# A change to a kernel

A Trainium2 kernel in raw Bass. Each change is traced through the code before it is run; then its result is given, and at the end why.

## The inputs

From the reference program:

~~~python
D_MODEL = 1024
BATCH = 1
SEQ = 512
DEPTH = 1
DEC_BATCH = 8
DEC_SEQ = 1
PAST_LEN = 4096
PAGE_SIZE = 128
D_A = D_MODEL
H_A = 8
DK_A = D_A // H_A
DV_A = D_A // H_A
D_B = D_MODEL
P_B = 64
H_B = D_B // P_B
N_STATE = 128
G_B = 2
CONV_W = 4
D_CONV_A = 2 * D_A
D_CONV_B = D_B + 2 * G_B * N_STATE
D_MIX = D_A + D_B
SPLIT_SIZES = (D_A, D_A, D_A, D_A, H_A, H_A, D_B, D_CONV_B, H_B)
D_PROJ = sum(SPLIT_SIZES)
CHUNK = 128
PEER_HEADS = 8
N_KEYS = 128
N_EXPERTS = N_KEYS * N_KEYS
D_KEY = 256
PEER_TOPK = 16
PEER_BLOCK = 256
EPS = 1e-6
kernel_name = 'hymba_mlstm_ssd_peer_step'
~~~

The reference program's inputs, by name, type and shape:

~~~text
x_prompt: float32 [1, 512, 1024]
x_sample: float32 [8, 1, 1024]
c_prompt: float32 [1, 1024]
c_sample: float32 [8, 1024]
state_mlstm_c: float32 [1, 8, 8, 128, 128]
state_mlstm_n: float32 [1, 8, 8, 128]
state_mlstm_m: float32 [1, 8, 8]
state_mlstm_conv: float32 [1, 8, 3, 2048]
state_ssm: float32 [1, 8, 16, 64, 128]
state_ssm_conv: float32 [1, 8, 3, 1536]
w_ada: float32 [1, 1024, 6144]
b_ada: float32 [1, 6144]
norm1_g: float32 [1, 1024]
norm2_g: float32 [1, 1024]
w_in: float32 [1, 1024, 6688]
mlstm_gate_b: float32 [1, 2, 8]
conv_a_w: float32 [1, 4, 2048]
conv_a_b: float32 [1, 2048]
mlstm_norm_g: float32 [1, 1024]
conv_b_w: float32 [1, 4, 1536]
conv_b_b: float32 [1, 1536]
dt_bias: float32 [1, 16]
a_log: float32 [1, 16]
d_skip: float32 [1, 16]
ssm_norm_g: float32 [1, 1024]
w_out: float32 [1, 2048, 1024]
peer_w_query: float32 [1, 1024, 2048]
peer_sub_keys: float32 [1, 2, 128, 128]
peer_u: float32 [1, 16384, 1024]
peer_v: float32 [1, 16384, 1024]
final_norm_g: float32 [1024]
~~~

## The kernel

This version passes the check below. Parts that the changes do not touch are left out, as marked.

~~~python
from contextlib import ExitStack
import concourse.bass as bass
from concourse import mybir
F32 = mybir.dt.float32
F32R = mybir.dt.float32r
BF16 = mybir.dt.bfloat16
U32 = mybir.dt.uint32
ALU = mybir.AluOpType
ACT = mybir.ActivationFunctionType
AX_X = mybir.AxisListType.X
P = 128
D = 1024
KD = D // P
T = 512
B = 8
N = T + B
HN = N // 2
L = 128
NC = T // L
# ... lines 20 to 28 left out
NKEY = 128
# ... lines 30 to 56 left out
class Area:
    def __init__(self, nc, ctx, name, size):
        self.nc, self.name, self.views = nc, name, 0
        self.offset = -(-nc.sbuf_base // 32) * 32
        ctx.enter_context(nc.sbuf_tensor(name, [P, size], F32))
def carve(area, at, shape, dt=F32):
    area.views += 1
    t = area.nc.alloc_sbuf_tensor_at(f"{area.name}_{area.views}", list(shape), dt, offset=area.offset + 4 * at)
    return t[tuple(slice(0, n) for n in shape)]
def halves(t):
    return t.rearrange("p (a n) -> p a n", a=2)
def bcast(ap, dim, n):
    return ap.unsqueeze(dim).to_broadcast(ap.shape[:dim] + (n,) + ap.shape[dim:])
class Modulation:
    GROUPS = 4
    def __init__(self, nc, S, cols):
        self.nc, self.S, self.cols = nc, S, cols
# ... lines 74 to 80 left out
    def turn(self, bank, rows):
        for m in range(self.cols // P):
            mm = self.nc.tensor.matmul(bank[:, 9 * m:9 * m + 9], rows[:, m * P:(m + 1) * P], self.S.sum9[:, :], start=True, stop=True)
        return mm
    def keep(self, bank, first, n):
        at = slice(first, first + n)
        return self.nc.vector.tensor_tensor(self.S.mod[:, at, :], bank[:, 0:9 * n].rearrange("p (c s) -> p c s", s=9),
                                            bcast(self.S.vec[:, V_BADA + first:V_BADA + first + n], 2, 9), ALU.add)
class Setup:
# ... lines 90 to 93 left out
        self.nc, self.A, self.S, self.XH, self.XL, self.x_dram = nc, A, S, XH, XL, x_dram
# ... lines 95 to 137 left out
        for tile, at, src in self.loads:
# ... lines 139 to 145 left out
        A, S = self.A, self.S
# ... lines 147 to 150 left out
        for at, col, n in ((0, IG0, 8), (32, IG0 + 8, 8), (64, DT0, 16)):
# ... lines 152 to 158 left out
        nc, S = self.nc, self.S
# ... lines 160 to 169 left out
        nc, S, ps, V = self.nc, self.S, self.ps, self.nc.vector
# ... lines 171 to 219 left out
        nc, S, A = self.nc, self.S, self.nc.scalar.activation
# ... lines 221 to 237 left out
        S, A = self.S, self.nc.scalar.activation
# ... lines 239 to 245 left out
    def keep_gates(self, act, own):
        act.wait_ge(self.gated, 1)
        for h in range(2):
            last = self.nc.scalar.activation(self.S.gate[:, h * HN:(h + 1) * HN], self.gate[h][0:96, 0:HN], ACT.Copy)
        own(last)
    def tensor(self, pe):
        nc, S, ps = self.nc, self.S, self.ps
# ... lines 253 to 274 left out
        def turn(i):
            pe.wait_ge(self.mrows_out, i + 1)
            self.M.turn(self.mod_bank[:, 36 * i:36 * i + 36], self.mrows[i % 2]).then_inc(self.mturned, 1)
# ... lines 278 to 290 left out
class Gates:
    def __init__(self, nc, S, R, O, ctx, spare, tail, banks):
        sem = ctx.sem
        self.nc, self.S, self.R, self.O, self.at = nc, S, R, O, 0
# ... lines 295 to 323 left out
        for at in (0, 32):
# ... lines 325 to 328 left out
        nc, S, R = self.nc, self.S, self.R
# ... lines 330 to 340 left out
    def scalar(self, act, own, part):
        nc, S, R = self.nc, self.S, self.R
# ... lines 343 to 355 left out
        elif part == 2:
            act.wait_ge(self.rowed, 2)
            for t in (self.row["inter"], self.row["w"], self.row["em"], self.rw, self.re, self.va, self.vb[:, 0:12]):
                last = A(t, t, ACT.Exp, scale=-1.0)
# ... lines 360 to 364 left out
    def vector(self, dve, own, part):
        S, R, v = self.S, self.R, self.nc.vector
# ... lines 367 to 391 left out
        elif part == 3:
            for c in range(NC):
                at = slice(c * L, (c + 1) * L)
                last = slice((c + 1) * L - 1, (c + 1) * L)
# ... lines 396 to 434 left out
class Ssd:
# ... lines 436 to 439 left out
        self.nc, self.S, self.R, self.O, self.z_in = nc, S, R, O, z_in
# ... lines 441 to 454 left out
        self.a, self.cb, self.py, self.px = banks
# ... lines 456 to 459 left out
        nc, S, m, HG = self.nc, self.S, self.m, self.HG
# ... lines 461 to 534 left out
        S, m, V, HG = self.S, self.m, self.nc.vector, self.HG
# ... lines 536 to 566 left out
    def exponents(self, dve, s, h):
        S, m = self.S, self.m
# ... lines 569 to 572 left out
        for c in range(NC):
            last = self.nc.vector.scalar_tensor_tensor(out=self.X[n % 2][:, c, :], in0=self.cb[:, c * L:(c + 1) * L], scalar=S.cols[:, c, 4, n:n + 1],
# ... lines 575 to 591 left out
        S, m, V, HG = self.S, self.m, self.nc.vector, self.HG
# ... lines 593 to 609 left out
def front_phase(nc, A, S, R, O, XH, XL, x_dram):
# ... lines 611 to 625 left out
    before = lambda n, act: sum(1 for i in range(n) if on_act[i] == act)
# ... lines 627 to 631 left out
    with Phase(nc) as ctx:
        sb = lambda n, s, d=F32: ctx.enter_context(nc.sbuf_tensor(f"{n}_in", s, d))
        wb = [sb(f"wb{i}", [P, KD, cols]) for i in range(2)]
        wH = [sb(f"wH{i}", [P, KD, P], F32R) for i in range(2)]
        wL = [sb(f"wL{i}", [P, KD, P], F32R) for i in range(2)]
        y = sb("y", [P, 2, T])
        ps = [ctx.enter_context(nc.psum_tensor(f"ps{i}_in", [P, 2, 512], F32)) for i in range(2)]
        banks = [ctx.enter_context(nc.psum_tensor(f"bank{i}_in", [P, 512], F32)) for i in range(4)]
        w_in = [ctx.sem(f"w_in{i}_in") for i in range(2)]
        high, low, product, by_act, by_dve, own_s, convd, used = (ctx.sem(f"{n}_in") for n in ("high", "low", "product", "by_act", "by_dve", "dve_own", "convd", "used"))
        X = Ssd(nc, S, R, O, ctx, 0, banks, by_act)
# ... lines 643 to 671 left out
        def _(act):
            own = Chain(act, G.act_own)
            def move_high(n):
                if n % per == 0:
                    act.wait_ge(w_in[n // per % 2], 16 * (n // (2 * per) + 1))
                if n >= 2:
                    act.wait_ge(product, n - 1)
                nc.scalar.activation(wH[n % 2][:, :, :], wb[n // per % 2][:, :, n % per * P:(n % per + 1) * P], ACT.Identity).then_inc(high, 1)
# ... lines 680 to 719 left out
        def _(pool):
            B0.pool(pool)
            for n in range(len(chunks)):
                pool.wait_ge(high, n + 1)
                nc.gpsimd.tensor_tensor(wL[n % 2][:, :, :], wb[n // per % 2][:, :, n % per * P:(n % per + 1) * P], wH[n % 2][:, :, :].bitcast(F32),
                                        ALU.subtract).then_inc(low, 1)
# ... lines 726 to 740 left out
        def _(pe):
            B0.tensor(pe)
            pe.wait_ge(low, 1)
# ... lines 744 to 754 left out
            for n in range(1, len(chunks)):
                pe.wait_ge(low, n + 1)
# ... lines 757 to 777 left out
        def _(dve):
            V = nc.vector
            own = Chain(dve, own_s)
            def conv(n, slot, raw, taps, stride, bias):
# ... lines 782 to 791 left out
                for j in (2, 1, 0):
                    d = 3 - j
                    last = V.scalar_tensor_tensor(out=yc[:, d:T], in0=x[:, 0:T - d], scalar=tap(j), in1=yc[:, d:T], op0=ALU.mult, op1=ALU.add)
                    if j:
                        own(last)
                last.then_inc(convd, 1)
# ... lines 798 to 816 left out
def mlstm_phase(nc, A, S, R, O):
    with Phase(nc) as ctx:
        sem = ctx.sem
        sb = lambda n, s: ctx.enter_context(nc.sbuf_tensor(n, s, F32))
# ... lines 821 to 824 left out
        X = [sb(f"x_ml{i}", [P, NC, L]) for i in range(2)]
# ... lines 826 to 830 left out
        bank = lambda n: ctx.enter_context(nc.psum_tensor(n, [P, 512], F32))
# ... lines 832 to 858 left out
        def _(pe):
# ... lines 860 to 888 left out
            def mod_turn(c):
                pe.wait_ge(mrows_out, c + 1)
                M.turn(pm[:, 9 * c:9 * c + 9], mrows[c % 2]).then_inc(mturned, 1)
# ... lines 892 to 938 left out
        def _(act):
            own = Chain(act, act_own)
            def keys_values(h):
# ... lines 942 to 945 left out
                for c in range(NC):
                    last = nc.scalar.activation(kw[h % 2][:, c, :], trk[:, c * L:(c + 1) * L], ACT.Copy, scale=col(c, 2, h))
                last.then_inc(kv_ready, 1)
# ... lines 949 to 951 left out
            def modulation(c):
# ... lines 953 to 955 left out
                nc.scalar.activation(mrows[c % 2][:, :], row_bank, ACT.Copy).then_inc(mrows_out, 1)
            def high(h):
                act.wait_ge(hmoved, h + 1)
                nc.scalar.activation(prompt(R.aH, h), S.proj[:, NQ + h, 0:T], ACT.Copy).then_inc(a_high, 1)
# ... lines 960 to 968 left out
            def tail_row(g):
# ... lines 970 to 972 left out
                nc.scalar.activation(tail[g], tail_bank[g % 4][0:11, :], ACT.Copy).then_inc(rowed, 1)
# ... lines 974 to 976 left out
            for h in range(H_A):
# ... lines 978 to 980 left out
                for c in range(NC):
                    n = NC * h + c
                    if c:
# ... lines 984 to 986 left out
                        nc.scalar.activation(ti[n % 2][:, :], st[n % 2][:, 130:130 + V1], ACT.Copy, scale=col(c, 1, h)).then_inc(scaled_i, 1)
# ... lines 988 to 996 left out
                if h >= 6:
                    act.wait_ge(turned, H_A)
                    for k in range(4 * (h - 6), 4 * (h - 6) + 4):
                        nc.scalar.activation(prompt(R.zH, k), S.proj[:, NZ + k, 0:T], ACT.Copy).then_inc(z_high, 1)
# ... lines 1001 to 1008 left out
            for v in range(2):
                nc.scalar.activation(R.wH[v], R.raw[0][:, :, v * P:(v + 1) * P].rearrange("p (a b) n -> p a b n", a=2), ACT.Copy).then_inc(w_high, 1)
# ... lines 1011 to 1016 left out
        def _(pool):
            own = Chain(pool, conv_own)
            v = nc.gpsimd
            def scale(f):
                pool.wait_ge(factor, f // 2 + 1)
                v.tensor_tensor(head(f), head(f), bcast(var[:, :, f], 2, P), ALU.mult).then_inc(normed, 1)
            def low(h):
                pool.wait_ge(a_high, h + 1)
                v.tensor_tensor(prompt(R.aL, h), S.proj[:, NQ + h, 0:T], prompt(R.aH, h).bitcast(F32), ALU.subtract).then_inc(a_low, 1)
# ... lines 1026 to 1038 left out
            for k in range(4):
                pool.wait_ge(z_high, k + 1)
                v.tensor_tensor(prompt(R.zL, k), S.proj[:, NZ + k, 0:T], prompt(R.zH, k).bitcast(F32), ALU.subtract).then_inc(z_low, 1)
            scale(4)
            scale(5)
            for k in range(4, KD):
                pool.wait_ge(z_high, k + 1)
                v.tensor_tensor(prompt(R.zL, k), S.proj[:, NZ + k, 0:T], prompt(R.zH, k).bitcast(F32), ALU.subtract).then_inc(z_low, 1)
# ... lines 1047 to 1058 left out
        def _(dve):
            own = Chain(dve, dve_own)
            V = nc.vector
            for i in range(2):
                last = V.memset(va[i][:, :, P:V1], 1.0)
            last.then_inc(ones_set, 1)
            V.memset(row_bank, 0.0).then_inc(cleared, 1)
            def exponents(h):
# ... lines 1067 to 1069 left out
                for c in range(NC):
                    last = V.scalar_tensor_tensor(out=X[h % 2][:, c, :], in0=mb[:, c * L:(c + 1) * L], scalar=col(c, 0, h),
                                                  in1=S.far[:, :], op0=ALU.subtract, op1=ALU.max)
                last.then_inc(xs, 1)
# ... lines 1074 to 1076 left out
            def denominators(g):
                dve.wait_ge(num_ready, NC * (2 * g + 2))
                last = num[:, :, 2 * g:2 * g + 2, P]
# ... lines 1080 to 1082 left out
            def centre(f):
                own(V.reduce_sum(mean[:, :, f], head(f), AX_X))
                own(V.tensor_scalar(mean[:, :, f], mean[:, :, f], 1.0 / P, None, ALU.mult))
                V.tensor_tensor(head(f), head(f), bcast(mean[:, :, f], 2, P), ALU.subtract).then_inc(centred, 1)
# ... lines 1087 to 1174 left out
def out_phase(nc, A, S, R, O, x_dram):
    SQ, BUFS = 2, 4
# ... lines 1177 to 1189 left out
    with Phase(nc) as ctx:
        sem = ctx.sem
        sb = lambda n, s, d=F32: ctx.enter_context(nc.sbuf_tensor(n, s, d))
        raw, wH, wL = R.raw, R.wH, R.wL
# ... lines 1194 to 1209 left out
        pv = [ctx.enter_context(nc.psum_tensor(f"pv{i}_sm", [P, 2, 512], F32)) for i in range(2)]
# ... lines 1211 to 1215 left out
        e = {n: sem(n + "_out") for n in ("high", "low", "product", "evicted", "homes", "x_in", "z_sq", "z_sum", "z_scaled", "z_rooted", "samples", "s_product", "s_rows", "s_turned",
# ... lines 1217 to 1230 left out
        def _(sp):
            def load_w(w):
                if 3 <= w < 10:
                    sp.wait_ge(e["low"], 2 * (w - 2))
# ... lines 1235 to 1268 left out
        def _(pool):
            def move_low(v):
                pool.wait_ge(e["high"], v - 1)
                blocked = lambda t: t.rearrange("p (a b) n -> p a b n", a=2)
                nc.gpsimd.tensor_tensor(wL[v % 2], blocked(raw[v // 2 % 2][:, :, v % 2 * P:(v % 2 + 1) * P]), wH[v % 2].bitcast(F32), ALU.subtract).then_inc(e["low"], 1)
            def decay(u):
# ... lines 1275 to 1279 left out
                for b in range(SQ):
                    s = SQ * (u % NU) + b
                    factor = ba[:, :, 4 + s] if u < NU else dec[:, :, s]
                    last = nc.gpsimd.tensor_tensor(st[u % BUFS][:, b], st[u % BUFS][:, b], bcast(factor, 2, P), ALU.mult)
                last.then_inc(m["decayed"], 1)
# ... lines 1285 to 1296 left out
        def _(pe):
# ... lines 1298 to 1302 left out
            def products(t):
# ... lines 1304 to 1306 left out
                if t % 2 == 0:
                    if v >= 2:
                        pe.wait_ge(e["low"], v - 1)
# ... lines 1310 to 1377 left out
        def _(act):
            own = Chain(act, m["act_own"])
            copy = lambda out, x: nc.scalar.activation(out, x, ACT.Copy)
            def move_high(v):
                if v >= 4:
                    act.wait_ge(w_in[v // 2 % 2], 16 * (v // 4))
                act.wait_ge(e["product"], v - 1)
                copy(wH[v % 2], raw[v // 2 % 2][:, :, v % 2 * P:(v % 2 + 1) * P].rearrange("p (a b) n -> p a b n", a=2)).then_inc(e["high"], 1)
# ... lines 1386 to 1421 left out
        def _(dve):
# ... lines 1423 to 1436 left out
            V.tensor_tensor(brow[32:32 + B, :], ph[0:B, :], brow[0:B, :].bitcast(F32), ALU.subtract).then_inc(m["rows"], 1)
# ... lines 1438 to 1442 left out
            def gather():
                for a in range(2):
# ... lines 1445 to 1447 left out
                    last = V.tensor_copy(dsk[ps], bb[ps, a::2, 20])
                last.then_inc(m["gathered"], 1)
# ... lines 1450 to 1457 left out
            def heads(s):
# ... lines 1459 to 1461 left out
                for h in range(H_A):
                    last = V.scalar_tensor_tensor(out=st[u][:, b, h, :], in0=pv[s % 2][:, h // 4, h % 4 * P:h % 4 * P + P], scalar=wk[:, s, h:h + 1],
                                                  in1=st[u][:, b, h, :], op0=ALU.mult, op1=ALU.add)
                last.then_inc(m["read"], 1)
# ... lines 1466 to 1468 left out
            def ssd(s):
# ... lines 1470 to 1472 left out
                for c in range(KD):
                    g = c // 4
                    last = V.scalar_tensor_tensor(out=st[u][:, b, c, :], in0=pv[s % 2][:, 0, g * P:(g + 1) * P], scalar=xd[:, c, s:s + 1],
                                                  in1=st[u][:, b, c, :], op0=ALU.mult, op1=ALU.add)
                own(last)
                for c in range(KD):
                    g = c // 4
                    last = V.tensor_tensor_reduce(out=junk[:, c, :], in0=pv[s % 2][:, 0, 256 + g * P:256 + (g + 1) * P], in1=st[u][:, b, c, :],
                                                  scale=1.0, scalar=0.0, op0=ALU.mult, op1=ALU.add, accum_out=yv[:, c, s:s + 1])
                own(last)
                dve.sem_inc(m["read"], 1)
# ... lines 1484 to 1544 left out
LOW = -3.0e38
TB = 32
NTB = T // TB
JG = 4
NG = NKEY // JG
UNITS = NKEY
def query_phase(nc, A, S, XH, XL, hT, qry, PH_, PL_, buffers, sample_rows, first):
# ... lines 1552 to 1556 left out
    with Phase(nc) as ctx:
        sb = lambda n, s: ctx.enter_context(nc.sbuf_tensor(f"{n}_query", s, F32))
# ... lines 1559 to 1561 left out
        wH = [carve(buffers, 4096 + 1024 * i, (P, KD, P), F32R) for i in range(2)]
# ... lines 1563 to 1566 left out
        ps = [ctx.enter_context(nc.psum_tensor(f"ps{i}_query", [P, 2, 512], F32)) for i in range(2)]
# ... lines 1568 to 1570 left out
        q = {n: sem(n + "_query") for n in ("high", "low", "product", "evicted", "shuffled", "scaled_dve", "scaled_pool", "gains", "x_high", "shifted", "x_low", "s_sq", "s_sum", "s_scaled",
# ... lines 1572 to 1576 left out
        def _(sp):
            for p in range(1, CHUNKS // per):
                if p >= 3:
                    sp.wait_ge(q["low"], per * (p - 1))
# ... lines 1581 to 1593 left out
        def _(pool):
            def move_low(n):
                pool.wait_ge(q["high"], n + 1)
                nc.gpsimd.tensor_tensor(wL[n % 2], raw(n), wH[n % 2].bitcast(F32), ALU.subtract).then_inc(q["low"], 1)
# ... lines 1598 to 1604 left out
        def _(act):
            own = Chain(act, q["act_own"])
            A_ = nc.scalar.activation
            def move_high(n):
                p = n // per
                if p and n % per == 0:
                    act.wait_ge(w_in[p % 2], 16 * ((p + 1) // 2))
                if n >= 2:
                    act.wait_ge(q["product"], n - 1)
                A_(wH[n % 2], raw(n), ACT.Copy).then_inc(q["high"], 1)
# ... lines 1615 to 1628 left out
            A_(XH[:, :, T:N], sample, ACT.Copy).then_inc(q["s_high"], 1)
            for n in range(2, CHUNKS):
                move_high(n)
                if n == 3:
                    act.wait_ge(q["s_turned"], 1)
                    A_(halves(rows[:, :]), pt[0:B, :, :], ACT.Copy).then_inc(q["s_row"], 1)
        @block.tensor
        def _(pe):
# ... lines 1637 to 1640 left out
            for n, h in [(0, 0), (1, 0), (0, 1), (1, 1)] + [(n, h) for n in range(2, CHUNKS) for h in range(2)]:
                if h == 0:
                    pe.wait_ge(q["low"], n + 1)
# ... lines 1644 to 1661 left out
        def _(dve):
# ... lines 1663 to 1665 left out
            for k in range(KD):
                if k not in BY_POOL:
                    V.tensor_tensor(hT[:, k, 0:T], S.xT[:, k, 0:T], S.rb[:, 0:T], ALU.mult).then_inc(q["scaled_dve"], 1)
                    if k == 0:
                        own(V.tensor_scalar(S.gs[:, :, :], S.mod[:, 32:32 + KD, :], 1.0, None, ALU.add))
                        V.tensor_tensor(S.gs[:, :, :], S.gs[:, :, :], bcast(S.vec[:, V_N2:V_N2 + KD], 2, 9), ALU.mult).then_inc(q["gains"], 1)
# ... lines 1672 to 1679 left out
            for k in range(KD):
# ... lines 1681 to 1683 left out
                V.tensor_tensor(XL[:, k, 0:T], hT[:, k, 0:T], XH[:, k, 0:T].bitcast(F32), ALU.subtract).then_inc(q["x_low"], 1)
# ... lines 1685 to 1690 left out
            V.tensor_tensor(XL[:, :, T:N], sample, XH[:, :, T:N].bitcast(F32), ALU.subtract).then_inc(q["s_low"], 1)
# ... lines 1692 to 1694 left out
WORK = 15360
class TopK:
    def __init__(self, nc, S, work, at, rows, H):
        self.nc, self.S, self.H, self.rows, self.end = nc, S, H, rows, at
# ... lines 1699 to 1711 left out
    def part(self, work, a, b=None, dt=F32):
# ... lines 1713 to 1716 left out
    def best_of(self, own, half, values, work, top, idx, lists):
        V = self.nc.vector
        at = slice(8 * half, 8 * half + 8)
        src = work if half else values
        for l in lists:
            last = V.max(top[:, l, at], src[:, l, :])
        own(last)
        for l in lists:
            last = V.max_index(idx[:, l, at], top[:, l, at], src[:, l, :])
            if not half:
                last = V.match_replace(work[:, l, :], top[:, l, at], src[:, l, :], LOW)
# ... lines 1728 to 1732 left out
        V, n, H = self.nc.vector, self.rows, self.H
# ... lines 1734 to 1750 left out
    def half_of(self, part):
        n = self.H * TOPK // 2
        return slice(0, 2 * n) if part is None else slice(part * n, (part + 1) * n)
    def find(self, part=None):
        at = self.half_of(part)
        n = at.stop - at.start
        return self.nc.vector.tensor_tensor(self.hit[:, at, :], bcast(self.posf.rearrange("p h k -> p (h k)")[:, at], 2, NCAND),
                                            bcast(self.S.iota[0:self.rows, 0:NCAND], 1, n), ALU.is_equal)
    def pick(self, engine, h):
        k = slice(h * TOPK, (h + 1) * TOPK)
        return engine.tensor_tensor(self.hit[:, k, :], self.hit[:, k, :], bcast(self.cidx[:, h, :], 1, TOPK), ALU.mult)
    def shift(self, own):
        V = self.nc.vector
        own(V.tensor_copy(self.sum, self.best[:, :, 0]))
        return V.tensor_tensor(self.best, self.best, bcast(self.sum, 2, TOPK), ALU.subtract)
    def gates(self, own, out):
        V = self.nc.vector
        own(V.reduce_sum(self.sum, self.best, AX_X))
        own(V.reciprocal(self.sum, self.sum))
        own(V.tensor_tensor(out.rearrange("p (h k) -> p h k", h=self.H), self.best, bcast(self.sum, 2, TOPK), ALU.mult))
    def numbers(self, own, part=None):
        at = self.half_of(part)
        own(self.nc.vector.reduce_sum(self.ei[:, at], self.hit[:, at, :], AX_X))
    def experts(self, own, row, column):
        V = self.nc.vector
# ... lines 1776 to 1780 left out
class Hidden:
    def __init__(self, nc, A, S, ctx, pa, hidden_dram):
        sb = lambda n, s, d=F32: ctx.enter_context(nc.sbuf_tensor(f"{n}_hid", s, d))
        self.nc, self.S, self.dram, self.pa = nc, S, hidden_dram, pa
# ... lines 1785 to 1791 stand in the diff
        self.stored = [ctx.sem(f"ge_stored{i}") for i in range(2)]
        self.turned, self.high, self.low, self.hidden, self.gelued = (ctx.sem(f"{n}_hid") for n in ("turned", "high", "low", "hidden", "gelued"))
    def load(self, sp, p):
# ... lines 1795 to 1798 left out
    def turn(self, dve, u):
        p = u // 2
        if u % 2 == 0:
            dve.wait_ge(self.u_in[p % 2], 64 * (p // 2 + 1))
        if u >= 2:
            dve.wait_ge(self.low, u - 1)
        self.nc.vector.transpose(self.ut[:, u % 2].rearrange("p k (b r) -> p b k r", b=4),
# ... lines 1806 to 1826 stand in the diff
        if u % 2 == 0 and p >= 2:
            act.wait_ge(self.stored[p % 2], 16 * (p // 2))
        act.wait_ge(self.hidden, u + 1)
        self.nc.scalar.activation(self.ge[p % 2][:, u % 2, :], self.pa[u % 2][:, :], ACT.Gelu).then_inc(self.gelued, 1)
# ... lines 1831 to 1833 left out
def quads_by_unit():
    counts = [0] * UNITS
# ... lines 1836 to 1840 left out
    for u in range(69, 69 + 4 * extra, 4):
        counts[u] += 1
    first = [sum(counts[:u]) for u in range(UNITS + 1)]
# ... lines 1844 to 1850 stand in the diff
    POOL_PICKS = 6
    LISTS = {1: range(0, 2), 3: range(2, 4), 4: range(4, 7), 5: range(7, 10), 6: range(10, 13), 7: range(13, 16)}
    PER_BLOCK = TB // 4
    with Phase(nc) as ctx:
# ... lines 1855 to 1857 left out
        quad = [b.rearrange("p (a n) -> p a n", n=P) for b in bank]
        H = Hidden(nc, A, S, ctx, bank[6:8], hidden_dram)
        work, sc = S.work, S.area
        K = TopK(nc, S, work, 0, P, PH)
# ... lines 1862 to 1869 stand in the diff
        rows = [carve(work, D * i, (P, D)) for i in range(4)]
        us, xs = rows[0:2], rows[2:4]
        ef, dot, act_s, w_s = (ctx.enter_context(nc.sbuf_tensor(f"{n}_sm2", [P, B], F32)) for n in ("ef", "dot", "act", "w"))
# ... lines 1873 to 1876 left out
        yrow = carve(work, 4096, (B, D))
        gain_row = carve(work, 12288, (P, KD, P))
        sq = [carve(work, 13312 + 512 * i, (P, T)) for i in range(2)]
        sq_sum = carve(work, 14336, (P, T))
        out = [carve(work, D * t, (P, KD, P)) for t in range(NC)]
        vs = [carve(work, 2048 * i, (P, 2, D)) for i in range(2)]
        flat = lambda t: t[:, :, :].rearrange("p a b -> p (a b)")
        vH = [carve(work, 4096, (P, JG, D), F32R), flat(S.pH).rearrange("p (a b) -> p a b", b=D)]
# ... lines 1885 to 1895 stand in the diff
        e = {n: sem(n + "_end") for n in ("gain_in", "finished", "residual", "squared", "added", "summed", "scaled", "rooted", "turned", "ready", "y_out", "act_own",
                                          "s_sq", "s_sum", "s_scaled", "s_rooted", "s_y", "s_turned", "s_row", "s_out")}
        block = ctx.enter_context(nc.Block())
# ... lines 1899 to 1902 left out
        def _(sp):
            sp.dma_start(keys, A["peer_sub_keys"][0].rearrange("j k d -> k j d")).then_inc(keys_in, 16)
            def load_v(i, o, s, q):
                sp.wait_ge(v_low, 2 * JG * i + (2 * JG * o + JG * s + 2 * q + 2))
                sp.dma_start(vs[q], vv[:, bass.ds(8 * i + (8 * o + 4 * s + 2 * q), 2), :]).then_inc(v_in[q], 16)
            def load_weights(i, o, s):
                sp.wait_ge(w_low, 2 * JG * i + (2 * JG * o + JG * (s + 1)))
# ... lines 1910 to 1913 left out
            for p in range(UNITS // 2):
# ... lines 1915 to 1928 left out
            sp.wait_ge(H.turned, UNITS)
            for b in range(2):
                sp.wait_ge(H.stored[b], 16 * (UNITS // 4))
            load_weights(0, 0, 1)
            load_v(0, 0, 1, 1)
            sp.wait_ge(m["multiplied"], T // 4)
# ... lines 1935 to 1940 left out
            for t in range(NC):
                sp.wait_ge(e["ready"], t + 1)
                sp.dma_start(O["y_p"][0, t * L:(t + 1) * L, :], out[t].rearrange("p k n -> p (k n)")).then_inc(e["y_out"], 16)
            sp.wait_ge(e["y_out"], 16 * NC)
        @block.gpsimd
        def _(pool):
# ... lines 1947 to 1955 left out
            def value_low(i, o, s, j):
                pool.wait_ge(v_high, 2 * JG * i + (2 * JG * o + JG * s + j + 1))
                nc.gpsimd.tensor_tensor(vL[s][:, j, :], vs[j // 2][:, j % 2, :], vH[s][:, j, :].bitcast(F32), ALU.subtract).then_inc(v_low, 1)
            H.move_low(pool, 0)
            for u in range(UNITS):
                if u + 1 < UNITS:
# ... lines 1962 to 1969 left out
                if 1 <= i <= NC and r < 2:
                    if r == 0:
                        pool.wait_ge(m["hit"], 2 * i)
# ... lines 1973 to 1982 stand in the diff
                    gather_u(1)
                if 83 <= u < 89:
# ... lines 1985 to 1988 left out
                        gather_v(b)
                if u == 98:
# ... lines 1991 to 1996 stand in the diff
                value_low(0, 0, 1, j)
            with pool.Fori(0, NG // 2 - 1) as i:
                for s in range(2):
                    for j in range(JG):
# ... lines 2001 to 2005 left out
                nc.gpsimd.tensor_tensor(sq_sum, sq_sum, sq[k % 2], ALU.add).then_inc(e["added"], 1)
        @block.vector
# ... lines 2008 to 2025 stand in the diff
                elif r == 8:
                    K.candidates(own)
# ... lines 2028 to 2046 left out
            def number(i, r):
# ... lines 2048 to 2053 left out
                elif r == 3:
                    K.experts(own, res[:, 0, :], res[:, 1, :]).then_inc(m["res"], 1)
            def select_samples(u):
# ... lines 2057 to 2067 left out
                elif u == 72:
# ... lines 2069 to 2072 left out
                    KS.experts(own, rs[:, 0, :], rs[:, 1, :]).then_inc(m["s_res"], 1)
            def samples(u):
                if u == 80:
                    dve.wait_ge(m["res_s"], NC + 1)
# ... lines 2077 to 2087 left out
                if u == 92:
                    dve.wait_ge(m["gelued_s"], 1)
                    V.tensor_tensor(w_s[:, :], act_s[:, :], S.sel[:, 2, T:N], ALU.mult).then_inc(m["weighed_s"], 1)
# ... lines 2091 to 2102 left out
                if u == 112:
                    dve.wait_ge(e["s_rooted"], 1)
                    own(V.tensor_tensor(x_s, x_s, bcast(r_s[:, :], 1, KD), ALU.mult))
                    V.tensor_tensor(x_s, x_s, bcast(S.vec[:, V_GF:V_GF + KD], 2, B), ALU.mult).then_inc(e["s_y"], 1)
            def weigh(s, j):
                return V.tensor_tensor(blocked(ab[s][:, j, :]), blocked(ab[s][:, j, :]), gb[s][:, :, j, :], ALU.mult)
            def weights_low(i, o, s, j):
                dve.wait_ge(w_high, 2 * JG * i + (2 * JG * o + JG * s + j + 1))
                V.tensor_tensor(wL[s][:, j, :], ab[s][:, j, :], wH[s][:, j, :].bitcast(F32), ALU.subtract).then_inc(w_low, 1)
            def group(i, o, s):
                dve.wait_ge(a_in[s], 16 * i + 16 * (o + 1))
                dve.wait_ge(g_in[s], 16 * i + 16 * (o + 1))
                for j in range(JG):
                    weigh(s, j).then_inc(weighted, 1)
                    weights_low(i, o, s, j)
            nc.vector.tensor_copy(qs.rearrange("p j h b -> p h j b"),
                                  qry[:, :, T:N].rearrange("p (h j) b -> p h j b", j=2)).then_inc(gathered, 1)
# ... lines 2120 to 2133 stand in the diff
                samples(u)
                if u == TAIL + 3:
                    dve.wait_ge(a_in[0], 16)
                    dve.wait_ge(g_in[0], 16)
                    for j in range(JG):
                        weigh(0, j).then_inc(weighted, 1)
                if u == TAIL + 4:
                    for j in range(JG):
                        weights_low(0, 0, 0, j)
            dve.wait_ge(H.hidden, UNITS)
# ... lines 2144 to 2156 left out
            for t in range(NC):
                V.scalar_tensor_tensor(out=out[t], in0=banks[:, :, t * L:(t + 1) * L], scalar=r_p[:, t:t + 1],
                                       in1=gain_row, op0=ALU.mult, op1=ALU.mult).then_inc(e["ready"], 1)
        @block.scalar
        def _(act):
            act.wait_ge(keys_t, 1)
            nc.scalar.activation(keysT, quad[4][:, 0:2, :], ACT.Copy).then_inc(keys_s, 1)
            act.wait_ge(scored, 1)
            nc.scalar.activation(S.scS[:, :, :], quad[4][0:PH * B, 0:2, :], ACT.Copy).then_inc(kept, 1)
# ... lines 2166 to 2173 stand in the diff
                    act.wait_ge(m[f"stored{b}"], 16 * (blk // 2))
                act.wait_ge(m["multiplied"], q + 1)
                n = q % PER_BLOCK
                nc.scalar.activation(stage[b][:, :, :, 4 * n:4 * n + 4].rearrange("p g j t -> p t (g j)"), quad[q % 4], ACT.Copy).then_inc(m["staged"], 1)
                if n == PER_BLOCK - 1:
                    act.wait_ge(m["staged"], q + 1)
                    act.dma_start(gv[:, blk], stage[b].rearrange("p g j t -> p g (j t)")).then_inc(m[f"stored{b}"], 16)
            def value_high(i, o, s, j):
                act.wait_ge(mixed, 2 * JG * i + (2 * JG * o + JG * s + j + 1))
                if j % 2 == 0:
                    act.wait_ge(v_in[j // 2], 32 * i + (32 * o + 16 * (s + 1)))
                nc.scalar.activation(vH[s][:, j, :], vs[j // 2][:, j % 2, :], ACT.Copy).then_inc(v_high, 1)
            def weights_high(i, o, s, j):
                act.wait_ge(weighted, 2 * JG * i + (2 * JG * o + JG * s + j + 1))
# ... lines 2188 to 2195 stand in the diff
                if u == TAIL + 4:
                    for j in range(JG):
                        weights_high(0, 0, 0, j)
                H.gelu(act, u)
                i, r = divmod(u, PER_TILE)
                if i < NC and r == 11:
                    act.wait_ge(m["shifted"], i + 1)
# ... lines 2203 to 2209 stand in the diff
                if u == 78:
                    act.wait_ge(m["res_t"], NC + 1)
                    nc.scalar.activation(S.sel[:, :, T:N], quad[5][:, 0:3, 0:B], ACT.Copy).then_inc(m["res_s"], 1)
# ... lines 2213 to 2219 left out
                if u == 116:
                    act.wait_ge(e["s_turned"], 1)
                    nc.scalar.activation(halves(yrow), banks[0:B, 4:6, :], ACT.Copy).then_inc(e["s_row"], 1)
                    act.wait_ge(e["s_row"], 1)
                    act.dma_start(O["y_s"].rearrange("b t d -> (b t) d"), yrow).then_inc(e["s_out"], 16)
                if u == TAIL:
                    act.wait_ge(e["s_out"], 16)
                if TAIL <= u < TAIL + JG:
                    value_high(0, 0, 0, u - TAIL)
            act.wait_ge(H.hidden, UNITS)
            for j in range(JG):
                value_high(0, 0, 1, j)
                weights_high(0, 0, 1, j)
            with act.Fori(0, NG // 2 - 1) as i:
                for s in range(2):
                    for j in range(JG):
# ... lines 2236 to 2246 left out
        def _(pe):
            pe.sem_inc(mixed, 2 * JG)
            pe.wait_ge(keys_in, 16)
            nc.tensor.transpose(quad[4][:, 0, :], keys[:, 0, :], S.ident[:, :])
            nc.tensor.transpose(quad[4][:, 1, :], keys[:, 1, :], S.ident[:, :]).then_inc(keys_t, 1)
            pe.wait_ge(keys_s, 1)
            pe.wait_ge(gathered, 1)
            for j in range(2):
                mm = nc.tensor.matmul(quad[4][0:PH * B, j, :], qs[:, j, :, :].rearrange("p h b -> p (h b)"), keysT[:, j, :], start=True, stop=True)
            mm.then_inc(scored, 1)
            for t in range(NC):
                for g in range(4):
                    n = 4 * t + g
                    if n >= 4:
                        pe.wait_ge(kept, n - 2)
                    for i in range(4):
                        l = 4 * g + i
# ... lines 2264 to 2299 stand in the diff
                if 94 <= u < 98:
                    if u == 94:
                        pe.wait_ge(m["weighed_s"], 1)
# ... lines 2303 to 2313 left out
                if u == 114:
                    pe.wait_ge(e["s_y"], 1)
                    for k in range(KD):
                        mm = nc.tensor.transpose(quad[4 + k // 4][0:B, k % 4, :], S.xT[:, k, T:N], S.ident[:, :])
                    mm.then_inc(e["s_turned"], 1)
            def products(s, j, k, start=False, stop=False):
                cols = slice(k * P, (k + 1) * P)
                for x, (v, w) in enumerate(((vH, wH), (vH, wL), (vL, wH))):
                    mm = nc.tensor.matmul(bank[k], v[s][:, j, cols], w[s][:, j, :], start=(start and x == 0), stop=(stop and x == 2))
                return mm
            def group(i, o, s, first=False):
                for j in range(JG):
                    n = 2 * JG * o + JG * s + j
                    pe.wait_ge(v_low, 2 * JG * i + (n + 1 + 4))
                    pe.wait_ge(w_low, 2 * JG * i + (n + 1 + 2 * JG))
                    for k in range(KD):
                        if first and j == 0 and k == 4:
                            pe.wait_ge(e["s_row"], 1)
                        if first and j == 0 and k == 6:
                            pe.wait_ge(H.gelued, UNITS)
                        mm = products(s, j, k, start=(first and j == 0))
                    mm.then_inc(mixed, 1)
            def turn(k):
                pe.wait_ge(e["residual"], k + 1)
                for t in range(NC):
                    mm = nc.tensor.transpose(quad[k][:, t, :], S.xT[:, k, t * L:(t + 1) * L], S.ident[:, :])
                mm.then_inc(e["turned"], 1)
            def last_group(s):
                pe.wait_ge(v_low, NKEY + 4)
                pe.wait_ge(w_low, NKEY + 2 * JG)
# ... lines 2344 to 2357 left out
            pe.wait_ge(m["staged"], T // 4)
# ... lines 2359 to 2367 left out
def program(nc, A, O, gates, hidden_dram):
    S, R = Buffers(), Buffers()
    with ExitStack() as whole:
        def sb(ctx, name, shape, dt=F32):
            t = ctx.enter_context(nc.sbuf_tensor(name, shape, dt))
            return t
        S.ident = sb(whole, "ident", [P, P])
        S.ones = sb(whole, "ones", [P, P])
        S.iota = sb(whole, "iota", [P, P])
        S.vec = sb(whole, "vec", [P, NVEC])
        S.mod = sb(whole, "mod", [P, 48, 9])
        S.rb = sb(whole, "rb", [P, N])
        S.gs = sb(whole, "gs", [P, KD, 9])
        S.xarea = Area(nc, whole, "xarea", KD * N)
        S.xT = carve(S.xarea, 0, (P, KD, N))
# ... lines 2383 to 2385 left out
        with ExitStack() as mixers:
# ... lines 2387 to 2400 left out
            S.projarea = Area(nc, mixers, "projarea", SLOTS * N)
# ... lines 2402 to 2414 left out
            with ExitStack() as ctx:
                R.wstage = Area(nc, ctx, "wstage", 4096)
# ... lines 2417 to 2419 left out
                R.wH, R.wL = [quads(2 * i) for i in range(2)], [quads(4 + 2 * i) for i in range(2)]
                w_out = A["w_out"][0].rearrange("(k p) n -> p k n", p=P)
                R.w_out_tile = lambda w: w_out[:, KD * (w % 2):KD * (w % 2) + KD, 2 * P * (w // 2):2 * P * (w // 2 + 1)]
                R.wq, R.wq_src = wq, A["peer_w_query"][0].rearrange("(k p) n -> p k n", p=P)[:, :, 0:2 * P]
                mlstm_phase(nc, A, S, R, O)
                out_phase(nc, A, S, R, O, x_dram)
# ... lines 2426 to 2432 stand in the diff
            S.sc = carve(S.area, 0, (P, NC, 16, NKEY))
            S.scS = sb(experts, "scS", [PH * B, 2, NKEY])
            S.work = Area(nc, experts, "work", WORK)
            qry = carve(S.work, 0, (P, 16, N))
            with ExitStack() as ctx:
# ... lines 2438 to 2440 left out
                query_phase(nc, A, S, hH, hL, h2T, qry, S.pH, S.pL, S.area, sample_rows, wq)
# ... lines 2442 to 2451 left out
def kernel(**inputs):
# ... lines 2453 to 2465 left out
    hidden = nc.dram_tensor("hidden_dram", (NKEY // 2, P, 2 * N), F32, kind="Internal").ap()
# ... lines 2467 to 2469 left out
~~~

## The check

Each version is built for the chip and then run in the instruction-level simulator with its race detector on. The run must end, and the outputs must be finite and agree with the reference within bounds. A version can fail by a data race, a semaphore race, a deadlock, NaN or inf, wrong values, a read of memory that it has not written, or a refusal by the build. The simulator fills memory that was never written with NaN and refuses most reads of bytes that still belong to an earlier tile.

## Change 1, to the kernel above

~~~diff
--- before.py
+++ after.py
@@ -1785,7 +1785,7 @@
         self.u = [sb(f"u{i}", [P, 2 * 4, D // 4]) for i in range(2)]
         self.ge = [sb(f"ge{i}", [P, 2, T]) for i in range(2)]
         self.ut = sb("ut", [P, 2, KD, P])
-        self.utH = sb("utH", [P, 2, KD, P], F32R)
+        self.utH = sb("utH", [P, 3, KD, P], F32R)
         self.utL = sb("utL", [P, 2, KD, P], F32R)
         self.uv = A["peer_u"][0].rearrange("(g r) (a f) -> a r g f", r=32, a=4)
         self.u_in = [ctx.sem(f"u_in{i}") for i in range(2)]
@@ -1806,21 +1806,25 @@
                                  self.u[p % 2][:, 4 * (u % 2):4 * (u % 2) + 4, :].rearrange("p b (k c) -> p b k c", k=KD)).then_inc(self.turned, 1)
     def move_high(self, act, u):
         act.wait_ge(self.turned, u + 1)
-        if u >= 2:
-            act.wait_ge(self.hidden, u - 1)
-        self.nc.scalar.activation(self.utH[:, u % 2], self.ut[:, u % 2], ACT.Copy).then_inc(self.high, 1)
+        if u >= 3:
+            act.wait_ge(self.hidden, u - 2)
+        self.nc.scalar.activation(self.utH[:, u % 3], self.ut[:, u % 2], ACT.Copy).then_inc(self.high, 1)
     def move_low(self, pool, u):
         pool.wait_ge(self.high, u + 1)
-        self.nc.gpsimd.tensor_tensor(self.utL[:, u % 2], self.ut[:, u % 2], self.utH[:, u % 2].bitcast(F32), ALU.subtract).then_inc(self.low, 1)
-    def hide(self, pe, u):
+        if u >= 2:
+            pool.wait_ge(self.hidden, u - 1)
+        self.nc.gpsimd.tensor_tensor(self.utL[:, u % 2], self.ut[:, u % 2], self.utH[:, u % 3].bitcast(F32), ALU.subtract).then_inc(self.low, 1)
+    def hide(self, pe, u, between):
         pe.wait_ge(self.low, u + 1)
         if u >= 2:
             pe.wait_ge(self.gelued, u - 1)
         n = 0
         for k in range(KD):
-            for w, x in ((self.utH, self.S.pH), (self.utH, self.S.pL), (self.utL, self.S.pH)):
-                mm = self.nc.tensor.matmul(self.pa[u % 2][:, :], w[:, u % 2, k, :], x[:, k, :], start=(n == 0), stop=(n == 3 * KD - 1))
+            for w, x in ((self.utH[:, u % 3], self.S.pH), (self.utH[:, u % 3], self.S.pL), (self.utL[:, u % 2], self.S.pH)):
+                mm = self.nc.tensor.matmul(self.pa[u % 2][:, :], w[:, k, :], x[:, k, :], start=(n == 0), stop=(n == 3 * KD - 1))
                 n += 1
+            if k in between:
+                between[k]()
         mm.then_inc(self.hidden, 1)
     def gelu(self, act, u):
         p = u // 2
@@ -1844,7 +1848,7 @@
     assert first[UNITS] == T // 4 and extra >= 0
     return [range(first[u], first[u + 1]) for u in range(UNITS)]
 def expert_phase(nc, A, S, O, qry, gates, hidden_dram, sample_rows):
-    OH = 3
+    OH = 2
     TAIL = 122
     QUADS = quads_by_unit()
     PER_TILE = UNITS // 2 // NC
@@ -1862,8 +1866,10 @@
         KS = TopK(nc, S, work, K.end, PH * B, 1)
         at = KS.end
         res, rs, rt = carve(work, at, (P, 3, P)), carve(work, at + 384, (PH * B, 3, TOPK)), carve(work, at + 432, (B, 3, P))
-        assert at + 432 + 384 <= 12288 and 12288 + 1024 * OH <= WORK
-        oh = [carve(work, 12288 + 1024 * i, (P, 2, 4, P)) for i in range(OH)]
+        low_gates = carve(work, at + 816, (P, T))
+        assert at + 816 + T <= 12288 and 12288 + 1536 * OH <= WORK
+        oh = [carve(work, 12288 + 1536 * i, (P, 3, 4, P), F32R) for i in range(OH)]
+        high_gates = carve(S.sel_area, 2 * N, (P, N), F32R)
         keys, keysT = carve(work, 8320, (P, 2, P)), carve(work, 8576, (P, 2, P))
         qs = carve(work, 8832, (P, 2, PH, B))
         stage = [carve(sc, 4096 * i, (P, NG, JG, TB)) for i in range(2)]
@@ -1885,11 +1891,11 @@
         vL = [carve(work, 8192, (P, JG, D), F32R), flat(S.pL).rearrange("p (a b) -> p a b", b=D)]
         ab = [carve(sc, 0, (P, JG, T)), flat(H.u[0]).rearrange("p (a b) -> p a b", b=T)]
         gb = [carve(sc, 2048, (P, NTB, JG, TB)), flat(H.u[1]).rearrange("p (a b c) -> p a b c", b=JG, c=TB)]
-        wH = [carve(sc, 4096, (P, JG, T), F32R), H.utH[:, :, :, :].rearrange("p a k n -> p (a k n)").rearrange("p (a b) -> p a b", b=T)]
+        wH = [carve(sc, 4096, (P, JG, T), F32R), H.utH[:, 0:2, :, :].rearrange("p a k n -> p (a k n)").rearrange("p (a b) -> p a b", b=T)]
         wL = [carve(sc, 6144, (P, JG, T), F32R), H.utL[:, :, :, :].rearrange("p a k n -> p (a k n)").rearrange("p (a b) -> p a b", b=T)]
         keys_in, keys_t, keys_s, gathered, scored, kept = (sem(n + "_sc") for n in ("keys_in", "keys_t", "keys_s", "gathered", "scored", "kept"))
         m = {n: sem(n + "_ex") for n in ("own", "shifted", "gates", "picked", "hit", "res", "res_t", "res_s", "s_shifted", "s_gates", "s_res", "s_moved",
-                                         "compared", "hot_dve", "hot_pool", "multiplied", "staged", "stored0", "stored1",
+                                         "lowered", "hot", "multiplied", "staged", "stored0", "stored1",
                                          "numbered", "us_in0", "us_in1", "xs_in0", "xs_in1", "dotted", "gelued_s", "weighed_s", "vs_in", "mixed_s", "accs")}
         v_in, a_in, g_in = ([sem(f"{n}_in{i}_v") for i in range(2)] for n in "vag")
         v_high, v_low, weighted, w_high, w_low, mixed = (sem(n + "_v") for n in ("high", "low", "weighted", "w_high", "w_low", "mixed"))
@@ -1973,10 +1979,6 @@
                     picked = K.pick(nc.gpsimd, 4 + r)
                     if r == 1:
                         picked.then_inc(m["picked"], 1)
-                for q in QUADS[u]:
-                    if q % 2:
-                        pool.wait_ge(m["compared"], q + 1)
-                        nc.gpsimd.tensor_tensor(oh[q % OH][:, 0], oh[q % OH][:, 0], bcast(S.sel[:, 2, 4 * q:4 * q + 4], 2, P), ALU.mult).then_inc(m["hot_pool"], 1)
                 if u == 80:
                     pool.wait_ge(m["numbered"], 1)
                     gather_u(0)
@@ -1991,6 +1993,8 @@
                     pool.wait_ge(m["mixed_s"], 4)
                     for b in range(4, B):
                         gather_v(b)
+                if u == TAIL:
+                    pool.wait_ge(m["hot"], T // 4)
                 if TAIL <= u < TAIL + JG:
                     value_low(0, 0, 0, u - TAIL)
             for j in range(JG):
@@ -2008,18 +2012,19 @@
         def _(dve):
             V = nc.vector
             own = Chain(dve, m["own"])
-            iota4 = bcast(bcast(S.iota[:, :], 1, 4), 1, 2)
             dve.sem_inc(w_low, 2 * JG)
             def one_hots(q):
                 o = oh[q % OH]
                 if q >= OH:
                     dve.wait_ge(m["multiplied"], q - OH + 1)
                 if q % (L // 4) == 0:
-                    dve.wait_ge(m["res_s"], q // (L // 4) + 1)
-                V.tensor_tensor(o, iota4, bcast(S.sel[:, 0:2, 4 * q:4 * q + 4], 3, P), ALU.is_equal).then_inc(m["compared"], 1)
-                if q % 2 == 0:
-                    dve.wait_ge(m["compared"], q + 1)
-                    V.tensor_tensor(o[:, 0], o[:, 0], bcast(S.sel[:, 2, 4 * q:4 * q + 4], 2, P), ALU.mult).then_inc(m["hot_dve"], 1)
+                    dve.wait_ge(m["lowered"], q // (L // 4) + 1)
+                for t in range(4):
+                    of = lambda n: S.sel[:, n, 4 * q + t:4 * q + t + 1]
+                    V.tensor_scalar(o[:, 0, t, :], S.iota[:, :], of(0), of(2), ALU.is_equal, ALU.mult)
+                    V.tensor_scalar(o[:, 1, t, :], S.iota[:, :], of(0), low_gates[:, 4 * q + t:4 * q + t + 1], ALU.is_equal, ALU.mult)
+                    last = V.tensor_scalar(o[:, 2, t, :], S.iota[:, :], of(1), None, ALU.is_equal)
+                last.then_inc(m["hot"], 1)
             def select(i, r):
                 if r in LISTS:
                     K.best_of_lists(own, S.sc[:, i, :, :], LISTS[r])
@@ -2120,14 +2125,19 @@
             H.turn(dve, 0)
             H.turn(dve, 1)
             dve.wait_ge(kept, 17)
+            H.turn(dve, 2)
             for u in range(UNITS):
-                if u + 2 < UNITS:
-                    H.turn(dve, u + 2)
+                if u + 3 < UNITS:
+                    H.turn(dve, u + 3)
                 i, r = divmod(u, PER_TILE)
                 if 1 <= i <= NC:
                     number(i - 1, r)
                 if i < NC:
                     select(i, r)
+                if 1 <= i <= NC and r == 5:
+                    toks = slice((i - 1) * L, i * L)
+                    dve.wait_ge(m["res_s"], i)
+                    V.tensor_tensor(low_gates[:, toks], quad[5][:, 2, :], S.sel[:, 2, toks], ALU.subtract).then_inc(m["lowered"], 1)
                 for q in QUADS[u]:
                     one_hots(q)
                 select_samples(u)
@@ -2166,8 +2176,8 @@
             for n in range(16):
                 act.wait_ge(scored, n + 2)
                 nc.scalar.activation(S.sc[:, n // 4, 4 * (n % 4):4 * (n % 4) + 4, :], quad[n % 4], ACT.Copy).then_inc(kept, 1)
-                if n == 11:
-                    H.move_high(act, 0)
+                if n in (11, 13):
+                    H.move_high(act, (n - 11) // 2)
             def evict(q):
                 b, blk = q // PER_BLOCK % 2, q // PER_BLOCK
                 if q % PER_BLOCK == 0 and blk >= 2:
@@ -2188,8 +2198,8 @@
                 nc.scalar.activation(wH[s][:, j, :], ab[s][:, j, :], ACT.Copy).then_inc(w_high, 1)
             ends = Chain(act, e["act_own"])
             for u in range(UNITS):
-                if u + 1 < UNITS:
-                    H.move_high(act, u + 1)
+                if u + 2 < UNITS:
+                    H.move_high(act, u + 2)
                 if u:
                     for q in QUADS[u - 1]:
                         evict(q)
@@ -2203,7 +2213,8 @@
                     nc.scalar.activation(K.best, K.best, ACT.Exp).then_inc(m["gates"], 1)
                 if 1 <= i <= NC and r == 4:
                     act.wait_ge(m["res_t"], i)
-                    nc.scalar.activation(S.sel[:, :, (i - 1) * L:i * L], quad[5][:, 0:3, :], ACT.Copy).then_inc(m["res_s"], 1)
+                    nc.scalar.activation(S.sel[:, 0:2, (i - 1) * L:i * L], quad[5][:, 0:2, :], ACT.Copy)
+                    nc.scalar.activation(high_gates[:, (i - 1) * L:i * L], quad[5][:, 2, :], ACT.Copy).then_inc(m["res_s"], 1)
                 if u == 71:
                     act.wait_ge(m["s_shifted"], 1)
                     nc.scalar.activation(KS.best, KS.best, ACT.Exp).then_inc(m["s_gates"], 1)
@@ -2264,36 +2275,35 @@
                         mm = nc.tensor.matmul(quad[g][:, i, :], qry[:, l, t * L:(t + 1) * L], keysT[:, l % 2, :], start=True, stop=True)
                     mm.then_inc(scored, 1)
             def place(q):
-                if q % 2:
-                    pe.wait_ge(m["hot_pool"], q // 2 + 1)
-                else:
-                    pe.wait_ge(m["hot_dve"], q // 2 + 1)
+                pe.wait_ge(m["hot"], q + 1)
                 if q >= 4:
                     pe.wait_ge(m["staged"], q - 3)
                 else:
                     pe.wait_ge(kept, 17)
+                o = oh[q % OH]
                 for t in range(4):
-                    mm = nc.tensor.matmul(quad[q % 4][:, t, :], oh[q % OH][:, 1, t, :], oh[q % OH][:, 0, t, :], start=True, stop=True)
+                    nc.tensor.matmul(quad[q % 4][:, t, :], o[:, 2, t, :], o[:, 0, t, :], start=True, stop=False)
+                    mm = nc.tensor.matmul(quad[q % 4][:, t, :], o[:, 2, t, :], o[:, 1, t, :], start=False, stop=True)
                 mm.then_inc(m["multiplied"], 1)
             def sample(b):
                 for k in range(KD):
                     mm = nc.tensor.matmul(bank[4][:, k * B + b:k * B + b + 1], rows[b % 4][:, k * P:(k + 1) * P], w_s[:, b:b + 1], start=True, stop=True)
                 mm.then_inc(m["mixed_s"], 1)
             for u in range(UNITS):
-                H.hide(pe, u)
+                H.hide(pe, u, {k: (lambda q=q: place(q)) for k, q in zip((1, 4, 7) if u < TAIL else (1, 3, 5), QUADS[u])})
                 i, r = divmod(u, PER_TILE)
                 if 1 <= i <= NC and r == 4:
                     pe.wait_ge(m["res"], i)
                     if i >= 2:
                         pe.wait_ge(m["res_s"], i - 1)
+                        pe.wait_ge(m["lowered"], i - 1)
                     for q in range(3):
                         mm = nc.tensor.transpose(quad[5][:, q, :], res[:, q, :], S.ident[:, :])
                     mm.then_inc(m["res_t"], 1)
-                for q in QUADS[u]:
-                    place(q)
                 if u == 78:
                     pe.wait_ge(m["s_moved"], 16 * PH)
                     pe.wait_ge(m["res_s"], NC)
+                    pe.wait_ge(m["lowered"], NC)
                     for q in range(3):
                         mm = nc.tensor.transpose(quad[5][:, q, 0:B], rt[:, q, :], S.ident[0:B, 0:B])
                     mm.then_inc(m["res_t"], 1)
@@ -2426,7 +2436,8 @@
         S.accs = sb(whole, "accs", [P, KD, B])
         sample_rows = nc.dram_tensor("sample_rows_dram", (B, D), F32, kind="Internal").ap()
         with ExitStack() as experts:
-            S.sel = sb(experts, "sel", [P, 3, N])
+            S.sel_area = Area(nc, experts, "sel", 3 * N)
+            S.sel = carve(S.sel_area, 0, (P, 3, N))
             S.pH = sb(experts, "pH", [P, KD, T], F32R)
             S.pL = sb(experts, "pL", [P, KD, T], F32R)
             S.area = Area(nc, experts, "area", NC * 16 * NKEY)
~~~

### Trace

1. Hunks.
- `utH` grows from 2 to 3 slots.
- `move_high` uses slot `u % 3` and waits `hidden >= u-2`; `move_low` gains `hidden >= u-1`; `hide` calls `between[k]()` inside its accumulation.
- `OH` 3 to 2.
- New `low_gates`; `oh` becomes F32R (P,3,4,P); new `high_gates` aliasing `S.sel[:, 2]`.
- `wH[1]` takes `utH[:, 0:2]`.
- Semaphores `compared`, `hot_dve`, `hot_pool` replaced by `lowered`, `hot`.
- Pool's multiply removed; Pool waits `hot >= T//4` at TAIL.
- `one_hots` rewritten as 12 `tensor_scalar`.
- DVE turns run 3 ahead; DVE writes `low_gates` from `quad[5]` at r == 5.
- ACT `move_high` runs 2 ahead; the `sel` copy is split in two.
- `place` is two matmuls per token, moved into `hide`; new `lowered` waits on PE.
- `S.sel` becomes a carve of `sel_area`.

2. Does the startup lock? DVE: `turn(0)`, `turn(1)`, `kept >= 17`, `turn(2)` needing `low >= 1`. ACT: `move_high(0)` at n = 11 needs `turned >= 1`, `move_high(1)` at n = 13 needs `turned >= 2`. Both turns precede the `kept` wait, so `kept` reaches 17. Pool's `move_low(0)` needs `high >= 1` only. Closed.

3. Does the steady loop lock? DVE trip u: `turn(u+3)` needs `low >= u+2`, that is `move_low(u+1)`, which needs `high >= u+2` and `hidden >= u`, the end of `hide(u-1)`. That now contains `place(q)` for `QUADS[u-1]`, needing `hot` from DVE trip u-1, already issued. ACT trip u: `move_high(u+2)` needs `turned >= u+3` (DVE trip u-1) and `hidden >= u`. `hide(u)` needs `gelued >= u-1` (ACT trip u-2). With three quads in a unit, `one_hots(q+2)` waits `multiplied >= q+1`, from `place(q)` inside `hide(u)`, which needs `low >= u+1` and no later DVE work. `place(q)` waits `staged >= q-3`, `evict(q-4)`; with at most three quads in unit u, q-4 lies in unit u-1 or earlier, evicted in ACT trip u behind waits met by `hide(u-1)` and DVE trip u-1. A unit with more than three quads would lose a `place` in `zip`; the counts (1836 to 1840) are left out. At u = 20 (i = 1, r = 4) PE transposes after `hide(20)`, waiting `res >= 1` from DVE trip 19; ACT copies in trip 20; DVE trip 21 waits `res_s >= 1` after `turn(24)`, which needs `hidden >= 21`. No cycle. `one_hots(0)` must come at u >= 21; it follows the `lowered` block in the trip, and the first quad's unit is left out.

4. Slots. `utH[u % 3]` was last read by `hide(u-3)`: `hidden >= u-2` covers it, and Pool's read is behind `hide`'s `low` wait. `utL[u % 2]` was read by `hide(u-2)`: the new `hidden >= u-1`. `ut[u % 2]` stays under `low >= u-1`. After the loop `wH[1]` overlays slots 0 and 1; unit 127 uses slot 1, and `act.wait_ge(H.hidden, UNITS)` precedes `weights_high(0, 0, 1, j)`. All ordered.

5. `then_inc(self.hidden)` is attached after `place` at k = 7 was issued. `mm` is local to `hide` and still names its last matmul, so `hidden` does not cover that `place`; `evict` waits `multiplied` itself. The interleaved groups use banks 0 to 3 against 6 and 7. The Trainium skill, PSUM — Partial Sum Buffer, states a first matmul clears written-bits only in its own bank, and each token's pair completes before the next start. Sums hold.

6. Bank 5, two readers. ACT reads `quad[5]`, increments `res_s` on the second copy; DVE reads after `res_s >= i`. The first copy carries no increment; the same PSUM page gives ScalarE's queue as strict FIFO, which favours the later increment covering it. PE overwrites after `res_s >= i-1` and `lowered >= i-1`; at u = 78 after `lowered >= 4` (DVE trip 69). ACT's read at u = 78 follows `res_t >= 5`, hence `lowered >= 4`. Some other uses of bank 5 lie in omitted lines. No collision shown.

7. Who writes `S.sel[:, 2, toks]` under that name? Before, ACT wrote `S.sel[:, :, ...]`. Now prompt columns of row 2 are written only as `high_gates`, a separate tensor from `alloc_sbuf_tensor_at` at word 1040, and read as `S.sel[:, 2, toks]` in the `low_gates` subtraction and as `of(2)`. The bytes coincide: row 2 starts at 2·520 = 1040. The read is ordered by `res_s >= i`. The last writer of those bytes, though, is another tensor than the one read. The other hi/lo pairs read back through the writing name (`vH[s][:, j, :].bitcast(F32)`). Here `S.sel` has written rows 0 and 1 at tokens 0 to 127, never row 2, when DVE reads it at u = 21. The simulator refuses most reads of bytes that belong to another tile; this read is of that kind on every schedule.

8. `oh` at words 12288 to 15360 equals WORK exactly: 12288 + 3072. `qry` spans 8320 words, no overlap. Every element of `oh` is written by `one_hots` before `place`. `oh[q % 2]` is reused under `multiplied >= q-1`. The 12 writes are disjoint, reading only data ordered by `lowered`, including `low_gates` written by DVE itself. Both pointer scalars are F32. The Trainium skill does not say whether `tensor_scalar` may output float32r; VectorE `tensor_tensor` writes F32R `XL` already.

9. `low_gates` at `at + 816`, 512 words; `at` is left out. If it overlaps `keysT` or `qs` (8576 to 8960), those are finished under `kept >= 17`. If it overlaps `vL[0]` (8192 to 12288), Pool's `hot >= 128` at TAIL orders it. That needs the last `one_hots` to be independent of Pool's trip 122: DVE trip 122 needs `move_low(123)`, issued at the top of Pool's trip 122; quads at u >= 123 would need `move_low(124)`, behind the wait, and would lock. The `u < TAIL` split suggests quads at 122; the counts are left out. `vH[0]` (4096 to 8192) could also overlap; undetermined.

10. Space. `utH` grows 4096 bytes per partition. The total cannot be formed.

11. Weighing. Synchronisation closes on the printed lines. Open and undecidable: SBUF space, the tail quads. The one finding that follows from printed lines is step 7: `S.sel[:, 2, toks]` read at u = 21 over bytes written only as `high_gates`. If ownership goes by tensor name, the run is expected to stop there with a refused read; if only by bytes, the values are right and the version should pass. The refusal is forecast.

Verdict before the run: it reads memory that it has not written, or goes out of bounds (chance of passing: 36 in 100).

### Result

The version read memory that it had not written, or went out of bounds.

~~~text
RuntimeError: Attempt to read data for sbuf tensor sel_1_7649 (id: 151) accessed memory that's potentially conflicting with
  - sel_2_8797 (line 64, 
~~~

## Trying a fix

Step 7 found this fault: `sel_1_7649` is most likely `S.sel`, the first carve of `sel_area`, and `sel_2_8797` is `high_gates`, the second. The message is cut inside its line-64 entry. Both printed prompt reads of row 2, the subtraction and `of(2)`, must go through `high_gates`.

~~~diff
--- before.py
+++ after.py
@@ -2022,5 +2022,5 @@
                 for t in range(4):
                     of = lambda n: S.sel[:, n, 4 * q + t:4 * q + t + 1]
-                    V.tensor_scalar(o[:, 0, t, :], S.iota[:, :], of(0), of(2), ALU.is_equal, ALU.mult)
+                    V.tensor_scalar(o[:, 0, t, :], S.iota[:, :], of(0), high_gates[:, 4 * q + t:4 * q + t + 1].bitcast(F32), ALU.is_equal, ALU.mult)
                     V.tensor_scalar(o[:, 1, t, :], S.iota[:, :], of(0), low_gates[:, 4 * q + t:4 * q + t + 1], ALU.is_equal, ALU.mult)
                     last = V.tensor_scalar(o[:, 2, t, :], S.iota[:, :], of(1), None, ALU.is_equal)
@@ -2138,5 +2138,5 @@
                     toks = slice((i - 1) * L, i * L)
                     dve.wait_ge(m["res_s"], i)
-                    V.tensor_tensor(low_gates[:, toks], quad[5][:, 2, :], S.sel[:, 2, toks], ALU.subtract).then_inc(m["lowered"], 1)
+                    V.tensor_tensor(low_gates[:, toks], quad[5][:, 2, :], high_gates[:, toks].bitcast(F32), ALU.subtract).then_inc(m["lowered"], 1)
                 for q in QUADS[u]:
                     one_hots(q)
~~~

Both reads now use the tensor that ACT wrote, at the same bytes and behind the same `res_s` wait; `bitcast(F32)` keeps both pointer scalars of one dtype. Space and semaphore counts stay. The sample write through `S.sel[:, :, T:N]` touches other columns, so it harms only if ownership follows a whole span. The omitted place of `low_gates` and the tail quads could still hide a second fault, but a pass is more likely. Chance of passing: 77 in 100.

The patched version passed the check.

The pass confirms that reading row 2's prompt columns through `high_gates` meets the check; it was not run on a chip. The addresses, the values and the `res_s` wait are as before, so the patch only quiets the check and gives up nothing of the change. No other printed line reads those columns through `S.sel`. The two hunks were run together, so the one at `of(2)` is not proven alone.

## Why change 1 failed

The rule comes from the message and the check: in most reads, bytes last written under one tensor may not be read under another. In the earlier kernel ScalarE wrote `S.sel[:, :, ...]` itself, so writer and reader shared the name.

By the code the bytes are the same and `res_s` orders the read, so only the checker objects (not run on a chip).

The trace in hindsight. Step 7 decided it and holds.

The result settles step 11's doubt: ownership of the bytes goes by tensor name. The patched version differs only in those two reads, so the SBUF space (step 10), the quad counts and tail wait (steps 3, 9), the place of `low_gates` (step 9), the F32R `tensor_scalar` output (step 8) and the copy without an increment (step 6) all pass the check. Steps 3, 6, 9 and 10 rested partly on left-out lines.

The sample write through `S.sel[:, :, T:N]`, the risk that the forecast named, passes too.

To carry over. When a change carves a second tensor (such as an F32R view) over part of an existing buffer and moves a write to it, list every read of those bytes and check that each goes through the name that now writes them, with `bitcast` where the dtype differs.
